# Filler identity matmuls on TensorE in the idle stretches at the start of the MoE phase (routing and slot assignment)

A Trainium2 kernel in raw Bass, reviewed for correctness before it was run.

## The reference

~~~python
import math
import jax, jax.numpy as jnp
from jax import lax
import numpy as np
D_MODEL = 1024
BATCH = 1
SEQ = 256
DEPTH = 2
DN_ALPHA = (2 * DEPTH) ** 0.25
DN_BETA = (8 * DEPTH) ** -0.25
LN_EPS = 1e-5
CONV_WIDTH = D_MODEL // 2
CONV_GROUPS = 8
CONV_TAPS = 3
LRU_WIDTH = D_MODEL // 2
LRU_HEADS = 8
LRU_HEAD_DIM = LRU_WIDTH // LRU_HEADS
LRU_CONV_TAPS = 4
LRU_C = 8.0
L0_IN_COLS = 3 * CONV_WIDTH + 2 * LRU_WIDTH
N_HEADS = 16
HEAD_DIM = 64
N_KV_GROUPS = 4
HEADS_PER_GROUP = N_HEADS // N_KV_GROUPS
KV_WIDTH = N_KV_GROUPS * HEAD_DIM
CMP_STRIDE = 16
CMP_BLOCK = 2 * CMP_STRIDE
CMP_HIDDEN = 256
SEL_BLOCK = 64
N_SEL = 16
WINDOW = 512
Q_BLOCK = 128
ROPE_THETA = 10000.0
L1_IN_COLS = N_HEADS * HEAD_DIM + 6 * KV_WIDTH + 3 * N_HEADS
FORCE = 1e4
NEG = -1e30
TINY = 1e-30
N_GROUPS = 4
EXPERTS_PER_GROUP = 8
N_EXPERTS = N_GROUPS * EXPERTS_PER_GROUP
TOP_K = 2
EXPERT_FF = 512
MOE_BLOCK = 256
kernel_name = "hybrid_conv_rglru_nsa_hiermoe_deepnorm"
F32 = jnp.float32
def _layernorm(x, g, b):
    xf = x.astype(F32)
    mu = jnp.mean(xf, -1, keepdims=True)
    var = jnp.mean(jnp.square(xf - mu), -1, keepdims=True)
    y = (xf - mu) * lax.rsqrt(var + LN_EPS)
    return (y * g.astype(F32) + b.astype(F32)).astype(x.dtype)
def _causal_dwconv(x, w):
    taps, S = w.shape[0], x.shape[1]
    xp = jnp.pad(x, ((0, 0), (taps - 1, 0), (0, 0)))
    y = xp[:, 0:S] * w[0]
    for k in range(1, taps):
        y = y + xp[:, k:k + S] * w[k]
    return y
def _rglru(xc, w_a, b_a, w_x, b_x, lam):
    Bn, S, C = xc.shape
    xh = xc.reshape(Bn, S, LRU_HEADS, LRU_HEAD_DIM)
    r = jax.nn.sigmoid((jnp.einsum('bshi,hij->bshj', xh, w_a).reshape(Bn, S, C) + b_a).astype(F32))
    i = jax.nn.sigmoid((jnp.einsum('bshi,hij->bshj', xh, w_x).reshape(Bn, S, C) + b_x).astype(F32))
    log_a = -LRU_C * r * jax.nn.softplus(-lam.astype(F32))
    a = jnp.exp(log_a)
    mult = jnp.sqrt(jnp.maximum(-jnp.expm1(2.0 * log_a), 0.0))
    u = mult * i * xc.astype(F32)
    def comb(left, right):
        a1, b1 = left
        a2, b2 = right
        return a1 * a2, a2 * b1 + b2
    _, h = lax.associative_scan(comb, (a, u), axis=1)
    return h.astype(xc.dtype)
def _even_mixer(x, w_in, conv_w, lru_conv_w, lru_conv_b, w_a, b_a, w_x, b_x, lam, w_out):
    z = x @ w_in
    W = CONV_WIDTH
    bg, cg, hc, gate, xl = jnp.split(z, [W, 2 * W, 3 * W, 3 * W + LRU_WIDTH], axis=-1)
    y_conv = bg * _causal_dwconv(cg * hc, conv_w)
    xc = _causal_dwconv(xl, lru_conv_w) + lru_conv_b
    y_lru = _rglru(xc, w_a, b_a, w_x, b_x, lam) * jax.nn.gelu(gate)
    return jnp.concatenate([y_conv, y_lru], axis=-1) @ w_out
def _rope(x, cos, sin):
    xf = x.astype(F32)
    x1, x2 = jnp.split(xf, 2, axis=-1)
    c = cos[None, :, None, :]
    s = sin[None, :, None, :]
    return jnp.concatenate([x1 * c - x2 * s, x2 * c + x1 * s], axis=-1).astype(x.dtype)
def _masked_softmax(s, mask):
    s = jnp.where(mask, s, NEG)
    s = s - jnp.max(s, axis=-1, keepdims=True)
    p = jnp.exp(s) * mask
    return p / jnp.maximum(jnp.sum(p, axis=-1, keepdims=True), TINY)
def _compress(k, pe, w1, w2):
    Bn, S, G, dk = k.shape
    ch = k.reshape(Bn, S // CMP_STRIDE, CMP_STRIDE, G, dk)
    blocks = jnp.concatenate([ch[:, :-1], ch[:, 1:]], axis=2)
    blocks = blocks + pe[None, None, :, None, :]
    flat = blocks.transpose(0, 1, 3, 2, 4).reshape(Bn, blocks.shape[1], G, CMP_BLOCK * dk)
    return jax.nn.gelu(flat @ w1) @ w2
def _nsa_mixer(x, w_in, cmp_k_pe, cmp_k_w1, cmp_k_w2, cmp_v_pe, cmp_v_w1, cmp_v_w2, w_out):
    Bn, S, _ = x.shape
    G, R, dk = N_KV_GROUPS, HEADS_PER_GROUP, HEAD_DIM
    z = x @ w_in
    qd = N_HEADS * HEAD_DIM
    cuts = [qd + j * KV_WIDTH for j in range(7)]
    q, kc, vc, ks, vs, kw, vw, gl = jnp.split(z, cuts, axis=-1)
    q = q.reshape(Bn, S, N_HEADS, dk)
    kc, vc, ks, vs, kw, vw = [t.reshape(Bn, S, G, dk) for t in (kc, vc, ks, vs, kw, vw)]
    pos = jnp.arange(S, dtype=F32)
    inv = ROPE_THETA ** (-jnp.arange(0, dk, 2, dtype=F32) / dk)
    ang = pos[:, None] * inv[None, :]
    cos, sin = jnp.cos(ang), jnp.sin(ang)
    q = _rope(q, cos, sin)
    kc = _rope(kc, cos, sin)
    ks = _rope(ks, cos, sin)
    kw = _rope(kw, cos, sin)
    gates = jax.nn.sigmoid(gl.astype(F32)).reshape(Bn, S, G, R, 3)
    kcmp = _compress(kc, cmp_k_pe, cmp_k_w1, cmp_k_w2)
    vcmp = _compress(vc, cmp_v_pe, cmp_v_w1, cmp_v_w2)
    n_cmp = kcmp.shape[1]
    n_slc = S // SEL_BLOCK
    n_top = min(N_SEL, n_slc)
    ksb = ks.reshape(Bn, n_slc, SEL_BLOCK, G, dk).transpose(0, 3, 1, 2, 4)
    vsb = vs.reshape(Bn, n_slc, SEL_BLOCK, G, dk).transpose(0, 3, 1, 2, 4)
    kwp = jnp.pad(kw, ((0, 0), (WINDOW, 0), (0, 0), (0, 0)))
    vwp = jnp.pad(vw, ((0, 0), (WINDOW, 0), (0, 0), (0, 0)))
    c_start = jnp.arange(n_cmp) * CMP_STRIDE
    j_idx = jnp.arange(n_slc)
    j_start = j_idx * SEL_BLOCK
    overlap = ((c_start[:, None] < j_start[None, :] + SEL_BLOCK)
               & (c_start[:, None] + CMP_BLOCK > j_start[None, :])).astype(F32)
    scale = HEAD_DIM ** -0.5
    bidx = jnp.arange(Bn)[:, None, None, None]
    gidx = jnp.arange(G)[None, :, None, None]
    def block(qi):
        qs = qi * Q_BLOCK
        t = qs + jnp.arange(Q_BLOCK)
        qb = lax.dynamic_slice_in_dim(q, qs, Q_BLOCK, 1).reshape(Bn, Q_BLOCK, G, R, dk)
        gb = lax.dynamic_slice_in_dim(gates, qs, Q_BLOCK, 1)
        s_c = jnp.einsum('bqgrd,bcgd->bgrqc', qb, kcmp).astype(F32) * scale
        m_c = (c_start + CMP_BLOCK - 1)[None, :] <= t[:, None]
        p_c = _masked_softmax(s_c, m_c)
        o_c = jnp.einsum('bgrqc,bcgd->bqgrd', p_c.astype(x.dtype), vcmp)
        imp = jnp.einsum('bgrqc,cj->bgqj', p_c, overlap)
        bt = t // SEL_BLOCK
        forced = ((j_idx[None, :] == 0) | (j_idx[None, :] == bt[:, None])
                  | (j_idx[None, :] == bt[:, None] - 1))
        future = j_idx[None, :] > bt[:, None]
        imp = jnp.where(forced, FORCE, jnp.where(future, -FORCE, imp))
        _, sel = lax.top_k(imp, n_top)
        ksel = ksb[bidx, gidx, sel]
        vsel = vsb[bidx, gidx, sel]
        s_s = jnp.einsum('bqgrd,bgqnkd->bgrqnk', qb, ksel).astype(F32) * scale
        kpos = sel[..., None] * SEL_BLOCK + jnp.arange(SEL_BLOCK)
        m_s = (kpos <= t[None, None, :, None, None]).reshape(Bn, G, 1, Q_BLOCK, n_top * SEL_BLOCK)
        p_s = _masked_softmax(s_s.reshape(Bn, G, R, Q_BLOCK, n_top * SEL_BLOCK), m_s)
        p_s = p_s.reshape(Bn, G, R, Q_BLOCK, n_top, SEL_BLOCK).astype(x.dtype)
        o_s = jnp.einsum('bgrqnk,bgqnkd->bqgrd', p_s, vsel)
        kwb = lax.dynamic_slice_in_dim(kwp, qs, WINDOW + Q_BLOCK, 1)
        vwb = lax.dynamic_slice_in_dim(vwp, qs, WINDOW + Q_BLOCK, 1)
        wpos = qs - WINDOW + jnp.arange(WINDOW + Q_BLOCK)
        m_w = ((wpos[None, :] <= t[:, None]) & (wpos[None, :] > t[:, None] - WINDOW)
               & (wpos[None, :] >= 0))
        s_w = jnp.einsum('bqgrd,bkgd->bgrqk', qb, kwb).astype(F32) * scale
        p_w = _masked_softmax(s_w, m_w).astype(x.dtype)
        o_w = jnp.einsum('bgrqk,bkgd->bqgrd', p_w, vwb)
        o = gb[..., 0:1] * o_c + gb[..., 1:2] * o_s + gb[..., 2:3] * o_w
        return o.astype(x.dtype).reshape(Bn, Q_BLOCK, N_HEADS * dk)
    out = lax.map(block, jnp.arange(S // Q_BLOCK))
    out = out.transpose(1, 0, 2, 3).reshape(Bn, S, N_HEADS * dk)
    return out @ w_out
def _hier_moe(x, w_rg, b_rg, w_re, b_re, w_gate, w_up, w_down):
    Bn, S, D = x.shape
    T = Bn * S
    xf = x.reshape(T, D)
    tok_ar = jnp.arange(T)
    lg = (xf @ w_rg).astype(F32) + b_rg.astype(F32)
    pg = jax.nn.softmax(lg, axis=-1)
    g_star = jnp.argmax(lg, axis=-1)
    p_grp = pg[tok_ar, g_star][:, None]
    le = ((xf @ w_re).astype(F32) + b_re.astype(F32)).reshape(T, N_GROUPS, EXPERTS_PER_GROUP)
    pe = jax.nn.softmax(le[tok_ar, g_star], axis=-1)
    v, idx = lax.top_k(pe, TOP_K)
    w = p_grp * v / jnp.sum(v, axis=-1, keepdims=True)
    e = g_star[:, None] * EXPERTS_PER_GROUP + idx
    A = T * TOP_K
    e_flat = e.reshape(A)
    w_flat = w.reshape(A)
    tok = jnp.repeat(tok_ar, TOP_K)
    order = jnp.argsort(e_flat)
    e_s, tok_s, w_s = e_flat[order], tok[order], w_flat[order]
    counts = jnp.bincount(e_flat, length=N_EXPERTS)
    starts = jnp.cumsum(counts) - counts
    padded = (counts + MOE_BLOCK - 1) // MOE_BLOCK * MOE_BLOCK
    pad_end = jnp.cumsum(padded)
    pad_start = pad_end - padded
    dest = pad_start[e_s] + jnp.arange(A) - starts[e_s]
    n_blocks = -(-A // MOE_BLOCK) + N_EXPERTS
    P = n_blocks * MOE_BLOCK
    xs = jnp.zeros((P, D), x.dtype).at[dest].set(xf[tok_s])
    block_e = jnp.minimum(jnp.searchsorted(pad_end, jnp.arange(n_blocks) * MOE_BLOCK, side='right'),
                          N_EXPERTS - 1)
    def expert_block(args):
        xb, eb = args
        h = jax.nn.silu(xb @ w_gate[eb]) * (xb @ w_up[eb])
        return h @ w_down[eb]
    ys = lax.map(expert_block, (xs.reshape(n_blocks, MOE_BLOCK, D), block_e)).reshape(P, D)
    y = jnp.zeros((T, D), x.dtype).at[tok_s].add(ys[dest] * w_s[:, None].astype(x.dtype))
    return y.reshape(Bn, S, D)
def _moe_params(key, prefix):
    k = jax.random.split(key, 7)
    D = D_MODEL
    return {
        prefix + "router_group_w": jax.random.normal(k[0], (D, N_GROUPS), F32) * D ** -0.5,
        prefix + "router_group_b": jax.random.normal(k[1], (N_GROUPS,), F32) * 0.01,
        prefix + "router_expert_w": jax.random.normal(k[2], (D, N_EXPERTS), F32) * D ** -0.5,
        prefix + "router_expert_b": jax.random.normal(k[3], (N_EXPERTS,), F32) * 0.01,
        prefix + "expert_w_gate": jax.random.normal(k[4], (N_EXPERTS, D, EXPERT_FF), F32) * D ** -0.5,
        prefix + "expert_w_up": jax.random.normal(k[5], (N_EXPERTS, D, EXPERT_FF), F32) * D ** -0.5,
        prefix + "expert_w_down": jax.random.normal(k[6], (N_EXPERTS, EXPERT_FF, D), F32)
        * (EXPERT_FF ** -0.5 * DN_BETA),
    }
def _ln_params(key, prefix):
    k1, k2 = jax.random.split(key)
    return {prefix + "_g": 1.0 + 0.02 * jax.random.normal(k1, (D_MODEL,), F32),
            prefix + "_b": 0.02 * jax.random.normal(k2, (D_MODEL,), F32)}
def setup_inputs(seed: int = 0) -> dict:
    key = jax.random.key(seed)
    ks = jax.random.split(key, 32)
    D = D_MODEL
    p = {}
    p["x"] = jax.random.normal(ks[0], (BATCH, SEQ, D), F32)
    p["l0_w_in"] = jax.random.normal(ks[1], (D, L0_IN_COLS), F32) * D ** -0.5
    p["l0_conv_w"] = jax.random.normal(ks[2], (CONV_TAPS, CONV_WIDTH), F32) * CONV_TAPS ** -0.5
    p["l0_lru_conv_w"] = jax.random.normal(ks[3], (LRU_CONV_TAPS, LRU_WIDTH), F32) * LRU_CONV_TAPS ** -0.5
    p["l0_lru_conv_b"] = jax.random.normal(ks[4], (LRU_WIDTH,), F32) * 0.01
    p["l0_lru_w_a"] = jax.random.normal(ks[5], (LRU_HEADS, LRU_HEAD_DIM, LRU_HEAD_DIM), F32) * LRU_HEAD_DIM ** -0.5
    p["l0_lru_b_a"] = jax.random.normal(ks[6], (LRU_WIDTH,), F32) * 0.01
    p["l0_lru_w_x"] = jax.random.normal(ks[7], (LRU_HEADS, LRU_HEAD_DIM, LRU_HEAD_DIM), F32) * LRU_HEAD_DIM ** -0.5
    p["l0_lru_b_x"] = jax.random.normal(ks[8], (LRU_WIDTH,), F32) * 0.01
    u = jax.random.uniform(ks[9], (LRU_WIDTH,), F32, minval=0.9, maxval=0.999)
    a0 = u ** (1.0 / LRU_C)
    p["l0_lru_lambda"] = jnp.log(a0) - jnp.log1p(-a0)
    p["l0_w_out"] = jax.random.normal(ks[10], (CONV_WIDTH + LRU_WIDTH, D), F32) * (D ** -0.5 * DN_BETA)
    p.update(_ln_params(ks[11], "l0_ln1"))
    p.update(_moe_params(ks[12], "l0_"))
    p.update(_ln_params(ks[13], "l0_ln2"))
    ones_kv = jnp.ones((KV_WIDTH,), F32)
    beta_kv = jnp.full((KV_WIDTH,), DN_BETA, F32)
    col_scale = jnp.concatenate([jnp.ones((N_HEADS * HEAD_DIM,), F32), ones_kv, beta_kv, ones_kv, beta_kv,
                                 ones_kv, beta_kv, jnp.ones((3 * N_HEADS,), F32)])
    p["l1_w_in"] = jax.random.normal(ks[14], (D, L1_IN_COLS), F32) * (D ** -0.5) * col_scale[None, :]
    p["l1_cmp_k_pe"] = jax.random.normal(ks[15], (CMP_BLOCK, HEAD_DIM), F32) * 0.02
    p["l1_cmp_k_w1"] = jax.random.normal(ks[16], (CMP_BLOCK * HEAD_DIM, CMP_HIDDEN), F32) * (CMP_BLOCK * HEAD_DIM) ** -0.5
    p["l1_cmp_k_w2"] = jax.random.normal(ks[17], (CMP_HIDDEN, HEAD_DIM), F32) * CMP_HIDDEN ** -0.5
    p["l1_cmp_v_pe"] = jax.random.normal(ks[18], (CMP_BLOCK, HEAD_DIM), F32) * 0.02
    p["l1_cmp_v_w1"] = jax.random.normal(ks[19], (CMP_BLOCK * HEAD_DIM, CMP_HIDDEN), F32) * (CMP_BLOCK * HEAD_DIM) ** -0.5
    p["l1_cmp_v_w2"] = jax.random.normal(ks[20], (CMP_HIDDEN, HEAD_DIM), F32) * CMP_HIDDEN ** -0.5
    p["l1_w_out"] = jax.random.normal(ks[21], (N_HEADS * HEAD_DIM, D), F32) * (D ** -0.5 * DN_BETA)
    p.update(_ln_params(ks[22], "l1_ln1"))
    p.update(_moe_params(ks[23], "l1_"))
    p.update(_ln_params(ks[24], "l1_ln2"))
    return p
def reference(x,
              l0_w_in, l0_conv_w, l0_lru_conv_w, l0_lru_conv_b, l0_lru_w_a, l0_lru_b_a, l0_lru_w_x,
              l0_lru_b_x, l0_lru_lambda, l0_w_out, l0_ln1_g, l0_ln1_b,
              l0_router_group_w, l0_router_group_b, l0_router_expert_w, l0_router_expert_b,
              l0_expert_w_gate, l0_expert_w_up, l0_expert_w_down, l0_ln2_g, l0_ln2_b,
              l1_w_in, l1_cmp_k_pe, l1_cmp_k_w1, l1_cmp_k_w2, l1_cmp_v_pe, l1_cmp_v_w1, l1_cmp_v_w2,
              l1_w_out, l1_ln1_g, l1_ln1_b,
              l1_router_group_w, l1_router_group_b, l1_router_expert_w, l1_router_expert_b,
              l1_expert_w_gate, l1_expert_w_up, l1_expert_w_down, l1_ln2_g, l1_ln2_b):
    mixers = (
        lambda h: _even_mixer(h, l0_w_in, l0_conv_w, l0_lru_conv_w, l0_lru_conv_b, l0_lru_w_a, l0_lru_b_a,
                              l0_lru_w_x, l0_lru_b_x, l0_lru_lambda, l0_w_out),
        lambda h: _nsa_mixer(h, l1_w_in, l1_cmp_k_pe, l1_cmp_k_w1, l1_cmp_k_w2, l1_cmp_v_pe, l1_cmp_v_w1,
                             l1_cmp_v_w2, l1_w_out),
    )
    norms1 = ((l0_ln1_g, l0_ln1_b), (l1_ln1_g, l1_ln1_b))
    norms2 = ((l0_ln2_g, l0_ln2_b), (l1_ln2_g, l1_ln2_b))
    moes = ((l0_router_group_w, l0_router_group_b, l0_router_expert_w, l0_router_expert_b,
             l0_expert_w_gate, l0_expert_w_up, l0_expert_w_down),
            (l1_router_group_w, l1_router_group_b, l1_router_expert_w, l1_router_expert_b,
             l1_expert_w_gate, l1_expert_w_up, l1_expert_w_down))
    for layer in range(DEPTH):
        x = _layernorm(DN_ALPHA * x + mixers[layer](x), *norms1[layer])
        x = _layernorm(DN_ALPHA * x + _hier_moe(x, *moes[layer]), *norms2[layer])
    return x
_drawn_inputs = setup_inputs
def setup_inputs(seed=0):
    import zlib
    import numpy as np
    out = dict(_drawn_inputs(seed))
    spreads = {}
    factors = {'l0_lru_conv_b': 7.359,
     'l0_lru_b_a': 64.0,
     'l0_lru_b_x': 64.0,
     'l0_router_group_b': 8.0,
     'l0_router_expert_b': 25.598,
     'l1_cmp_k_pe': 31.119,
     'l1_cmp_k_w1': 5.682,
     'l1_cmp_k_w2': 4.39,
     'l1_cmp_v_pe': 23.327,
     'l1_router_group_b': 64.0,
     'l1_router_expert_b': 31.259,
     'l1_ln2_g': 8.158,
     'l1_ln2_b': 7.805,
     'l0_ln2_g': 2.708}
    for name, (base, spread) in spreads.items():
        noise = np.random.default_rng([zlib.crc32(name.encode()), seed]).standard_normal(out[name].shape)
        drawn = base * np.exp(spread * noise) if base else spread * noise
        out[name] = __import__('jax').numpy.asarray(drawn.astype(out[name].dtype))
    for name, factor in factors.items():
        out[name] = (out[name] * factor).astype(out[name].dtype)
    return out
~~~

## The kernel before

This version passed the check below.

Parts that the change does not touch are left out, as marked.

~~~python
import concourse.bass as bass
from concourse import mybir
from contextlib import ExitStack
SEQ, D, FF, NE, NG = 256, 1024, 512, 32, 4
CW = 512
KT = D // 128
NT = SEQ // 128
WIN = 64
NSLOT = 2 * SEQ
NPAD = NSLOT + WIN
NWIN = SEQ // WIN
ALPHA = (2 * 2) ** 0.25
LN_EPS = 1e-5
NH, DK, NKV = 16, 64, 4
NBLK = SEQ // 16 - 1
NB = NBLK + 1
SCALE = DK ** -0.5
TINY = 1e-30
RING = 9
GL = 48
L0_COLS = [4 * CW, 3 * CW, CW, 2 * CW, 0]
L0_UNITS = 7
L1_UNITS = 9
MIX_BASE = [0, L0_UNITS + 3 * NE]
EXP_BASE = [L0_UNITS, L0_UNITS + 3 * NE + L1_UNITS]
L1_COLS = [2, 3, 4, 0, 1]
C_ID, C_UP, C_ONE, C_CAUS, C_IOTA, C_EPS, C_ROW, C_ALPHA = 0, 128, 256, 384, 512, 1024, 1025, 1026
N_CONST = 1154
A_ROPE, A_CMPA, A_CMPM, A_OWN, N_ATT = 0, 128, 160, 192, 200
P_CONV, P_LCONV, P_LCB, P_BA, P_BX, P_LAM = 0, 12, 28, 32, 36, 40
N_PARAM = 44
def program(nc, a, out):
    f32, i32, u32 = mybir.dt.float32, mybir.dt.int32, mybir.dt.uint32
    ALU, ACT, AX = mybir.AluOpType, mybir.ActivationFunctionType, mybir.AxisListType
    ctx = ExitStack()
    with ctx:
        def sb(name, shape, dt=f32):
            return ctx.enter_context(nc.sbuf_tensor(name, shape, dt))
        def sem(name):
            return ctx.enter_context(nc.semaphore(name))
# ... lines 41 to 60 left out
        bank = [ctx.enter_context(nc.psum_tensor(f"bank{i}", [128, 512], f32)) for i in range(8)]
        def w_(lo, n, parts=128, p0=0):
            return work[p0:p0 + parts, lo:lo + n]
        ident, upper, ones = cst[:, C_ID:C_ID + 128], cst[:, C_UP:C_UP + 128], cst[:, C_ONE:C_ONE + 128]
        causal, iota = cst[:, C_CAUS:C_CAUS + 128], cst[:, C_IOTA:C_IOTA + 512]
        catt = w_(12320, N_ATT)
# ... lines 67 to 118 left out
        P = w_(10752, 1536).rearrange("p (n s) -> p n s", n=3)
# ... lines 120 to 122 left out
        GB = [2048, 9600]
        S = {n: sem(n) for n in (
# ... lines 125 to 137 left out
        UNITS = 24
# ... lines 139 to 143 left out
        BLOCK_END = [3, 7, 15, 23]
        PT = [ring[:, (MIX_BASE[1] + 5 + i) % RING, :] for i in range(2)]
        GATHER = [0, 1, 7, 2, 3, 0, 1, 7]
# ... lines 147 to 169 left out
        def _(sp):
# ... lines 171 to 175 left out
            def expert_srcs(L, e):
# ... lines 177 to 179 left out
                return [w[bass.ds(e, 1)].rearrange("o (k p) c -> p (o k) c", p=128) for w in (g, u, d)]
            sp.dma_start(ident, a["consts"][:, C_ID:C_ID + 128]).then_inc(S["ident_loaded"], 16)
            sp.dma_start(x_tok[:, :, :], a["x"][0].rearrange("(t p) d -> p t d", p=128)).then_inc(S["x_loaded"], 16)
            for L in range(2):
# ... lines 184 to 222 left out
                                             (S["pv_done"], 4) if m < 7 else (S["resid_ps"], 8 + m - 4)))
                        load(n, src)
                def expert_loads(e, r):
                    for k, src in enumerate(expert_srcs(L, e)):
                        used = ("gu_done", "gu_done", "down_done")[k]
                        sp.wait_ge(S[used], NE * L + e - 2)
                        load(EXP_BASE[L] + 3 * r + k, src)
                with sp.Fori(0, 9) as i:
                    for r in range(3):
                        e = sp.snap(i * 3 + 3 + r)
                        expert_loads(e, r)
                for e in (30, 31):
                    expert_loads(e, e % 3)
                sp.wait_ge(S["offs_ready"], L + 1)
                most = sp.value_load(mxi[0:1, 0:1], min_val=0, max_val=SEQ)
                with sp.If(most > WIN):
                    v = ovf[L]
                    sp.wait_ge(S["down_done"], NE * L + NE - 1)
                    def again(e):
                        srcs = expert_srcs(L, e)
                        if not (type(e) is int and e == 0):
                            sp.wait_ge(v["down"], e * (NWIN - 1))
                        for k, src in enumerate(srcs):
                            dst = ring[:, slot_of(EXP_BASE[L] + k), :].rearrange("p (k c) -> p k c", k=src.shape[1])
                            sp.dma_start(dst, src).then_inc(v[("gate_in", "up_in", "down_in")[k]], 16)
                    again(0)
                    with sp.Fori(1, NE) as e:
                        again(sp.snap(e + 0))
                    sp.wait_ge(v["down"], NE * (NWIN - 1))
            for t in range(NT):
                for h in range(2):
                    sp.wait_ge(S[("x_half", "x_ready")[h]], 6 + t + 1)
                    cs = slice(512 * h, 512 * h + 512)
                    sp.dma_start(out[0, 128 * t:128 * (t + 1), cs], x_tok[:, t, cs]).then_inc(S["out_done"], 16)
            sp.wait_ge(S["out_done"], 64)
        @block.gpsimd
        def _(pool):
            pool.memset(xl[:, :, 0:3], 0.0).then_inc(S["pads_zeroed"], 1)
            pool.memset(cghc[:, :, 0:2], 0.0).then_inc(S["pads_zeroed"], 1)
            def bcast(src, n):
                return src.rearrange("(o n) -> o n", o=1).to_broadcast([128, n])
            def load_gb(L, which):
                g, b = gb_view(L, which)
                k = f"l{L}_ln{which + 1}"
                pool.dma_start(g, bcast(a[k + "_g"], D)).then_inc(S[("gb1_loaded", "gb2_loaded")[which]], 16)
                pool.dma_start(b, bcast(a[k + "_b"], D)).then_inc(S[("gb1_loaded", "gb2_loaded")[which]], 16)
            for L in range(2):
                if L == 1:
                    pool.wait_ge(S["x_ready"], 4)
                    pool.dma_start(glw, a["l1_w_in"][:, 2560:2608].rearrange("(k p) c -> p k c", p=128)).then_inc(S["l1small_loaded"], 16)
                    for u in range(2):
                        pool.dma_start(w2k[:, :, 64 * u:64 * u + 64], a["l1_cmp_k_w2"].rearrange("(m p) c -> p m c", p=128)).then_inc(S["l1small_loaded"], 16)
                    pool.dma_start(w2v, a["l1_cmp_v_w2"].rearrange("(m p) c -> p m c", p=128)).then_inc(S["l1small_loaded"], 16)
                    pool.dma_start(pe_, a["pe"]).then_inc(S["l1small_loaded"], 16)
                    pool.dma_start(catt, a["att_consts"]).then_inc(S["l1small_loaded"], 16)
                    pool.wait_ge(S["ct_ps"], 4)
                    for n in range(2):
                        pool.memset(blk[n][:, :, :, NBLK], 0.0).then_inc(S["blk_zeroed"], 1)
                    pool.wait_ge(S["blk_ready"], 2)
                    pool.memset(kcbd, 0.0).then_inc(S["kc_zeroed"], 1)
                    pool.wait_ge(S["z1_done"], 10)
                    pool.wait_ge(S["kc_zeroed"], 1)
                    for u in range(2):
                        if u:
                            pool.wait_ge(S["kpad_zeroed"], 1)
                        pool.memset(kpad[64 - 64 * u:128 - 64 * u, :, u], 0.0).then_inc(S["kpad_zeroed"], 1)
                    pool.wait_ge(S["kpad_zeroed"], 2)
                    for n in range(UNITS):
                        k = 4 if n < 8 else 2
                        pool.wait_ge(S["rs_ready"], n + 1)
                        pv = P[:, n % 3, :].rearrange("p (k s) -> p k s", k=k)
                        pool.tensor_tensor(pv, pv, arec[:, n % 3, 0:k].unsqueeze(2).to_broadcast([128, k, 512 // k]),
                                           ALU.mult).then_inc(S["p_scaled"], 1)
                if L == 0:
                    pool.wait_ge(S["ylru_ready"], 4)
                else:
                    pool.wait_ge(S["qT_ps"], 4)
                    pool.wait_ge(S["sc_cmp"], 2)
                load_gb(L, 0)
                pool.dma_start(wr, a[f"wr{L}"].rearrange("(k p) n -> p k n", p=128)).then_inc(S["router_loaded"], 16)
                pool.dma_start(rbias[:, :], bcast(a[f"br{L}"], 36)).then_inc(S["rbias_loaded"], 16)
                pool.wait_ge(S["resid_ps"], 8 * L + 4)
                load_gb(L, 1)
                pool.wait_ge(S["x_ready"], 4 * L + 2)
                pool.wait_ge(S["router_ps"], L + 1)
                pool.memset(xsT[:, :, NSLOT:NPAD], 0.0).then_inc(S["pads_zeroed"], 1)
                for h in range(2):
                    pool.wait_ge(*((S["pads_zeroed"], 3 + L) if h == 0 else (S["sel_zeroed"], 2 * L + 1)))
                    pool.memset(sel[h][64 - 64 * h:128 - 64 * h, :], 0.0).then_inc(S["sel_zeroed"], 1)
                pool.wait_ge(S["gather_ps"], 10 * (L + 1))
                pool.wait_ge(S["gather_act"], 5 * (L + 1))
                pool.wait_ge(S["gather_dve"], 5 * (L + 1))
                pool.wait_ge(S["pads_zeroed"], 3 + L)
                pool.wait_ge(S["offs_ready"], L + 1)
                def window(i, s):
                    off = pool.value_load(offi[0:1, bass.ds(i, 1)], min_val=0, max_val=NSLOT)
                    return lambda: pool.tensor_copy(xw, xsT[:, :, bass.ds(off, WIN)]).then_inc(s, 1)
                window(1, S["xw_ready"])()
                with pool.Fori(2, NE) as e:
                    copy = window(e, S["xw_ready"])
                    pool.wait_ge(S["gu_done"], e + NE * L)
                    copy()
                pool.wait_ge(S["gu_done"], NE * (L + 1))
                most = pool.value_load(mxi[0:1, 0:1], min_val=0, max_val=SEQ)
                with pool.If(most > WIN):
                    with pool.Fori(0, NE) as e:
                        for w in range(1, NWIN):
                            window(e + NE * w, ovf[L]["xw"])()
                            pool.wait_ge(ovf[L]["gu"], e * (NWIN - 1) + w)
        @block.tensor
        def _(pe):
            mm, tr = nc.tensor.matmul, nc.tensor.transpose
            def unit(n, k=KT):
                pe.wait_ge(full[slot_of(n)], arrived(n))
                return ring[:, slot_of(n), :].rearrange("p (k c) -> p k c", k=k)
            def transpose_x(t, count):
                for hf in range(2):
                    pe.wait_ge(S[("x_half", "x_ready")[hf]], count)
                    for c in range(4):
                        last = tr(bank[4 + 2 * t + hf][:, 128 * c:128 * c + 128],
                                  x_tok[:, t, 512 * hf + 128 * c:512 * hf + 128 * c + 128], ident)
                    last.then_inc(S["xT_ps"], 1)
            def project_out(L, src, t, h, ks=range(KT)):
                w = unit(MIX_BASE[L] + (5 if L == 0 else 7) + h)
                for k in ks:
                    last = mm(resid(2 * L, t, h), src[t][:, k, :], w[:, k, :], start=(k == 0), stop=(k == KT - 1))
                if ks[-1] == KT - 1:
                    last.then_inc(S["resid_ps"], 1)
            def mixer0():
                pe.wait_ge(S["x_loaded"], 16)
                for t in range(NT):
                    for hf in range(2):
                        for c in range(4):
                            last = tr(bank[2 * t + hf][:, 128 * c:128 * c + 128],
                                      x_tok[:, t, 512 * hf + 128 * c:512 * hf + 128 * c + 128], ident)
                        last.then_inc(S["x0T_ps"], 1)
                pe.wait_ge(S["unit0_half"], 16)
                pe.wait_ge(S["x0T_act"], 2)
                for k in range(KT):
                    if k == 4:
                        pe.wait_ge(S["x0T_dve"], 2)
                        w = unit(0)
                    else:
                        w = ring[:, 0, :].rearrange("p (k c) -> p k c", k=KT)
                    for m in range(4):
                        last = mm(bank[4 + m][:, 0:256], w[:, k, 128 * m:128 * m + 128], xT0[:, k, :], start=(k == 0), stop=(k == KT - 1))
                        if k == KT - 1 and m % 2:
                            last.then_inc(S["z0_done"], 1)
                for u in range(1, 5):
                    w = unit(u)
                    if u >= 3:
                        pe.wait_ge(S["z0_act"], 2 * (u - 1))
                    for m in range(4):
                        for k in range(KT):
                            last = mm(bank[2 * (u % 2) + m // 2][:, 256 * (m % 2):256 * (m % 2) + 256],
                                      w[:, k, 128 * m:128 * m + 128], xT0[:, k, :], start=(k == 0), stop=(k == KT - 1))
                        if m % 2:
                            last.then_inc(S["z0_done"], 1)
                    if u == 1:
                        pe.wait_ge(S["wbd_loaded"], 16)
                        pe.wait_ge(S["xc_ready"], 4)
                        for g in range(8):
                            last = mm(bank[4 + g // 2][:, 256 * (g % 2):256 * (g % 2) + 256], wbd[:, g, :], xc[:, g % 4, :],
                                      start=True, stop=True)
                            if g % 2:
                                last.then_inc(S["gate_ps"], 1)
                pe.wait_ge(S["ylru_ready"], 4)
                pe.wait_ge(S["z0_dve"], 4)
                for t in range(NT):
                    for h in range(2):
                        if t and h:
                            transpose_x(0, 1)
                        project_out(0, [yT[:, :, 128 * u:128 * u + 128] for u in range(NT)], t, h)
            def mixer1():
                for t in range(NT):
                    transpose_x(t, 3 + t)
                pe.wait_ge(S["xT_evac"], 4 * 2)
                def project_in(c, t):
                    w = unit(MIX_BASE[1] + c)
                    if c >= 2:
                        pe.wait_ge(S["z1_evac"], 2 * (c - 2) + t + 1)
                    for k in range(KT):
                        last = mm(bank[2 * (c % 2) + t][:, :], xT1[:, k, 128 * t:128 * t + 128], w[:, k, :],
                                  start=(k == 0), stop=(k == KT - 1))
                    last.then_inc(S["z1_done"], 1)
                def turn_c(n):
                    for t in range(NT):
                        if n == 0:
                            pe.wait_ge(S["kdup_done"], t + 1)
                            pe.wait_ge(S["z1_evac"], t + 1)
                        else:
                            pe.wait_ge(S["ct_evac"], t + 1)
                        for g in range(NKV):
                            last = tr(bank[5 + t][:, 128 * g:128 * g + 128], kd[:, n, t].rearrange("p g u d -> p g (u d)")[:, g, :], ident)
                        last.then_inc(S["ct_ps"], 1)
                def turn_q(t, x, b):
                    for j in range(4):
                        last = tr(bank[b][:, 128 * j:128 * j + 128], qz[:, t, x, j].rearrange("p u d -> p (u d)"), ident)
                    last.then_inc(S["qT_ps"], 1)
                project_in(0, 0)
                project_in(0, 1)
                project_in(1, 0)
                project_in(1, 1)
                pe.wait_ge(S["l1small_loaded"], 96)
                for k in range(KT):
                    last = mm(bank[4][0:GL, 0:SEQ], glw[:, k, :], xT1[:, k, :], start=(k == 0), stop=(k == KT - 1))
                last.then_inc(S["gl_done"], 1)
                turn_c(0)
                project_in(2, 0)
                pe.wait_ge(S["gT_ready"], 1)
                for t in range(NT):
                    last = tr(bank[4][:, 256 + 64 * t:256 + 64 * t + GL], gT[:, 128 * t:128 * t + 128], ident[0:GL, 0:GL])
                last.then_inc(S["gl_done"], 1)
                project_in(2, 1)
                turn_c(1)
                project_in(3, 0)
                project_in(3, 1)
                for b in range(2):
                    pe.wait_ge(S["ct_evac"], 4)
                    pe.wait_ge(S["z1_rope"], 4 + 2 * b)
                    for x in range(2):
                        for t in range(NT):
                            last = tr(bank[5 + b][:, 256 * x + 128 * t:256 * x + 128 * t + 128], krot[:, b, t, x], ident)
                    last.then_inc(S["kT_ps"], 1)
                project_in(4, 0)
                project_in(4, 1)
                w1 = [unit(MIX_BASE[1] + 5 + n, 16) for n in range(2)]
                pe.wait_ge(S["blk_ready"], 2)
                for k in range(16):
                    for n in range(2):
                        last = mm(bank[7][64 * n:64 * n + 64, 0:256], blk[n][:, k].rearrange("p g b -> p (g b)"), w1[n][:, k, :],
                                  start=(k == 0), stop=(k == 15))
                last.then_inc(S["cmp1_done"], 1)
                for t in range(NT):
                    pe.wait_ge(S["z1_rope"], 7 + t)
                    turn_q(t, 0, 2 + t)
                pe.wait_ge(S["cmp1_gelu"], 1)
                for m in range(2):
                    last = tr(bank[7][:, 256 + 128 * m:384 + 128 * m], hc[:, 128 * m:128 * m + 128], ident)
                last.then_inc(S["hc_ps"], 1)
                def compress():
                    pe.wait_ge(S["hc_evac"], 3)
                    pe.wait_ge(S["kpad_ready"], 2)
                    for m in range(2):
                        mm(bank[5][:, 0:64], w2k[:, m, :], hk[:, m, :], start=(m == 0), stop=(m == 1))
                    for x in range(2):
                        for m in range(2):
                            last = mm(bank[5][:, 64 + 64 * x:128 + 64 * x], hx[:, m, x, :], w2v[:, m, :], start=(m == 0), stop=(m == 1))
                    last.then_inc(S["cmp2_done"], 1)
                def scores(n):
                    t, x, j, us = unit_of(n)
                    N = 512 // len(us)
                    if n == 0:
                        pe.wait_ge(S["z1_evac"], 10)
                        pe.wait_ge(S["kpad_ready"], 4)
                        pe.wait_ge(S["qT_evac"], 2)
                    if n == 4:
                        pe.wait_ge(S["qT_evac"], 4)
                    if n >= 3:
                        pe.wait_ge(S["p_exp"], n - 2)
                    for i, u in enumerate(us):
                        last = mm(bank[n % 3][:, N * i:N * i + N], qT[:, t, x, j], kpad[:, x, u, :, 0:128 * (t + 1)], start=True, stop=True)
                    last.then_inc(S["sc_done"], 1)
                def turn(n):
                    if n >= 2:
                        pe.wait_ge(S["pt_evac"], n - 1)
                    if n < 2:
                        pe.wait_ge(S["qT_evac"], 4)
                    pe.wait_ge(S["p_scaled"], n + 1)
                    for i in range(4):
                        last = tr(bank[3 + n % 2][:, 128 * i:128 * i + 128], P[:, n % 3, 128 * i:128 * i + 128], ident)
                    last.then_inc(S["pt_ps"], 1)
                def values(B):
                    t, x = B // 2, B % 2
                    pe.wait_ge(S["pt_evac"], BLOCK_END[B] + 1)
                    if B == 0:
                        pe.wait_ge(S["vbd_ready"], 2)
                        pe.wait_ge(S["kc_evac"], 2)
                    if B >= 2:
                        pe.wait_ge(S["o_evac"], B - 1)
                    ob = bank[5 + x]
                    if t == 0:
                        pt = PT[x][:, 0:2048].rearrange("p (j u b q) -> p u b j q", j=4, u=2, b=2)
                    else:
                        pt = PT[x].rearrange("p (j u b q) -> p u b j q", j=4, u=2, b=4)
                    parts = 2 * (t + 1)
                    def add(i, first=False, end=False):
                        for u in range(2):
                            last = mm(ob[64 * u:64 * u + 64, :], vv[:, i % (t + 1), i // (t + 1), 2 * x + u, :], pt[:, u, i],
                                      start=first, stop=end)
                        return last
                    for i in range(parts - 1):
                        add(i, first=(i == 0))
                    if B == 0:
                        pe.wait_ge(S["pcT_evac"], 1)
                    for j in range(4):
                        for u in range(2):
                            mm(ob[64 * u:64 * u + 64, 128 * j:128 * j + 128], vbd[:, x, 2 * j + u, :], pcT[:, t, x, :], start=False, stop=False)
                    add(parts - 1, end=True).then_inc(S["pv_done"], 1)
                scores(0)
                scores(1)
                scores(2)
                compress()
                for t in range(NT):
                    pe.wait_ge(S["z1_rope"], 9 + t)
                    if t == 0:
                        pe.wait_ge(S["gl_evac"], 4)
                    else:
                        pe.wait_ge(S["qT_evac"], 2)
                    turn_q(t, 1, 4 - t)
                def scores_c(t):
                    pe.wait_ge(S["qT_evac"], 3 + t)
                    pe.wait_ge(S["kc_evac"], 2)
                    for x in range(2):
                        for j in range(4):
                            lo = 32 * (8 * t + 4 * x + j)
                            last = mm(bank[7][:, lo:lo + 32], qT[:, t, x, j], kcbd[:, x].rearrange("p u c -> p (u c)"), start=True, stop=True)
                    last.then_inc(S["sc_cmp"], 1)
                for n in range(UNITS):
                    if n + 3 < UNITS:
                        scores(n + 3)
                    if n == 0:
                        scores_c(0)
                    turn(n)
                    if n == 1:
                        scores_c(1)
                    if n == 4:
                        pe.wait_ge(S["pc_ready"], 1)
                        for t in range(NT):
                            for x in range(2):
                                last = tr(bank[7][:, 256 * t + 128 * x:256 * t + 128 * x + 128],
                                          pc[:, t, 8 * x:8 * x + 8].rearrange("p h c -> p (h c)"), ident)
                        last.then_inc(S["pcT_ps"], 1)
                    if n == 5:
                        values(0)
                    if n > 5 and n - 1 in BLOCK_END:
                        values(BLOCK_END.index(n - 1))
                    if n >= UNITS - 4:
                        pe.wait_ge(S["o_evac"], 2)
                        m = n - (UNITS - 4)
                        project_out(1, oT, 0, 0, range(2 * m, 2 * m + 2))
                values(3)
                project_out(1, oT, 0, 1)
                pe.wait_ge(S["o_evac"], 4)
                project_out(1, oT, 1, 0)
                transpose_x(0, 5)
                project_out(1, oT, 1, 1)
            def moe(L):
                for t in range(NT):
                    if t:
                        transpose_x(t, 4 * L + t + 1)
                    pe.wait_ge(S["router_loaded"], 16 * (L + 1))
                    pe.wait_ge(S["xT_evac"], 4 * (2 * L) + 2 * t + 2)
                    for k in range(KT):
                        last = mm(bank[0][:, 64 * t:64 * t + 36], moe_xT[:, k, 128 * t:128 * t + 128], wr[:, k, :],
                                  start=(k == 0), stop=(k == KT - 1))
                last.then_inc(S["router_ps"], 1)
                am = rt[:, 256:320].rearrange("p (t e) -> p t e", t=NT)
                pe.wait_ge(S["assign_ready"], L + 1)
                mm(bank[1][:, 0:64], upper, am.rearrange("p t e -> p (t e)"), start=True, stop=False)
                mm(bank[1][:, 32:64], ones, am[:, 0, :], start=False, stop=True)
                mm(bank[1][:, 64:96], ones, am[:, 0, :], start=True, stop=False)
                mm(bank[1][:, 64:96], ones, am[:, 1, :], start=False, stop=True).then_inc(S["pos_ps"], 1)
                pe.wait_ge(S["pick_ready"], 2 * L + 1)
                for c in range(KT):
                    for t in range(NT):
                        last = mm(bank[2 + c // 4][:, 128 * (c % 4):128 * (c % 4) + 128], x_tok[:, t, 128 * c:128 * c + 128],
                                  pick[:, t, 0:128], start=(t == 0), stop=(t == NT - 1))
                    if c % 4 == 3:
                        last.then_inc(S["gather_ps"], 1)
                def gather(c):
                    for t in range(NT):
                        last = mm(bank[GATHER[c]][:, 0:384], x_tok[:, t, 128 * c:128 * c + 128], pick[:, t, 128:512],
                                  start=(t == 0), stop=(t == NT - 1))
                    last.then_inc(S["gather_ps"], 1)
                pe.wait_ge(S["pick_ready"], 2 * L + 2)
                gather(0)
                gather(1)
                def gate_up(wg, wu, s, window=xw):
                    for k in range(KT):
                        mm(bank[4][0:64, :], window[:, k, :], wg[:, k, :], start=(k == 0), stop=(k == KT - 1))
                        last = mm(bank[4][64:128, :], window[:, k, :], wu[:, k, :], start=(k == 0), stop=(k == KT - 1))
                    last.then_inc(s, 1)
                def turn(s):
                    for c in range(4):
                        last = tr(bank[5][:, 128 * c:128 * c + 128], gu[:, 128 * c:128 * c + 128], ident)
                    last.then_inc(s, 1)
                def down(wd, hin, s):
                    for k in range(4):
                        mm(bank[6][0:64, :], hin[:, k, :], wd[:, k, 0:512], start=(k == 0), stop=(k == 3))
                        last = mm(bank[6][64:128, :], hin[:, k, :], wd[:, k, 512:1024], start=(k == 0), stop=(k == 3))
                    last.then_inc(s, 1)
                def scatter(s, end=False, extra=False):
                    for t in range(NT):
                        for h in range(2):
                            last = mm(bank[2 * t + h][:, :], sel[h][:, 128 * t:128 * t + 128], yw, start=False, stop=end,
                                      skip_group_check=extra)
                            if end:
                                last.then_inc(S["resid_ps"], 1)
                    if not end:
                        last.then_inc(s, 1)
                def arrive(n0, i, k):
                    pe.wait_ge(full[slot_of(n0)], i * 16 + arrived(n0))
                    return ring[:, slot_of(n0), :].rearrange("p (k c) -> p k c", k=k)
                def expert_in(e, r, i):
                    pe.wait_ge(S["xw_ready"], e + (NE - 1) * L)
                    wg, wu = [arrive(EXP_BASE[L] + 3 * r + k, i, KT) for k in range(2)]
                    gate_up(wg, wu, S["gu_done"])
                def expert_turn(e):
                    pe.wait_ge(S["gu_evac"], e + (NE * L + 1))
                    turn(S["turn_done"])
                def expert_down(e, r, i):
                    pe.wait_ge(S["h_ready"], e + (NE * L + 1))
                    down(arrive(EXP_BASE[L] + 3 * r + 2, i, 4), hT, S["down_done"])
                def expert_out(e, end=False):
                    pe.wait_ge(S["y_evac"], e + (NE * L + 1))
                    pe.wait_ge(S["sel_ready"], e + (NE * L + 1))
                    scatter(S["sc_out"], end)
                pe.wait_ge(S["gather_act"], 5 * L + 1)
                pe.wait_ge(S["gather_dve"], 5 * L + 1)
                gate_up(arrive(EXP_BASE[L], 0, KT), arrive(EXP_BASE[L] + 1, 0, KT), S["gu_done"], xsT[:, :, 0:WIN])
                gather(2)
                gather(3)
                expert_turn(0)
                gather(4)
                pe.wait_ge(S["gather_act"], 5 * L + 2)
                gather(5)
                expert_down(0, 0, 0)
                pe.wait_ge(S["gather_dve"], 5 * L + 2)
                gather(6)
                pe.wait_ge(S["gather_act"], 5 * L + 3)
                gather(7)
                pe.wait_ge(S["gather_dve"], 5 * L + 3)
                pe.wait_ge(S["gather_act"], 5 * L + 4)
                for n in range(2):
                    for c in range(2):
                        for t in range(NT):
                            last = mm(bank[2 + n][:, 256 * c + 128 * t:256 * c + 128 * t + 128],
                                      slotw[:, n, c, t:t + 1].to_broadcast([128, 128]), ident, start=True, stop=True)
                    last.then_inc(S["rows_ps"], 1)
                def alpha_x(t):
                    for h in range(2):
                        mm(bank[2 * t + h][:, :], alpha, x_tok[:, t, 512 * h:512 * h + 512], start=True, stop=False)
                pe.wait_ge(S["gather_dve"], 5 * L + 4)
                pe.wait_ge(S["gather_act"], 5 * (L + 1))
                alpha_x(0)
                expert_in(1, 1, 0)
                expert_turn(1)
                pe.wait_ge(S["rows_evac"], 2 * (L + 1))
                alpha_x(1)
                expert_down(1, 1, 0)
                expert_in(2, 2, 0)
                expert_out(0)
                expert_turn(2)
                expert_out(1)
                with pe.Fori(0, 9) as i:
                    for r in range(3, 6):
                        expert_in(i * 3 + r, r, i)
                        expert_down(i * 3 + (r - 1), r - 1, i)
                        expert_turn(i * 3 + r)
                        expert_out(i * 3 + (r - 1))
                expert_in(30, 30, 0)
                expert_down(29, 29, 0)
                expert_turn(30)
                expert_out(29)
                expert_down(30, 30, 0)
                expert_in(31, 31, 0)
                expert_turn(31)
                expert_out(30)
                pe.wait_ge(S["h_ready"], NE * (L + 1))
                most = pe.value_load(mxi[0:1, 0:1], min_val=0, max_val=SEQ)
                with pe.If(most > WIN):
                    v = ovf[L]
                    wg, wu = [ring[:, slot_of(EXP_BASE[L] + k), :].rearrange("p (k c) -> p k c", k=KT) for k in range(2)]
                    wd = ring[:, slot_of(EXP_BASE[L] + 2), :].rearrange("p (k c) -> p k c", k=4)
                    with pe.Fori(0, NE) as e:
                        for n in ("gate_in", "up_in", "down_in"):
                            pe.wait_ge(v[n], e * 16 + 16)
                        for w in range(1, NWIN):
# ... lines 702 to 709 left out
                            pe.wait_ge(v["sel"], 2 * c)
                            scatter(v["out"], extra=True)
                expert_down(31, 31, 0)
                expert_out(31, end=True)
            pe.wait_ge(S["ident_loaded"], 16)
            mixer0()
# ... lines 716 to 720 left out
        def _(act):
# ... lines 722 to 769 left out
            def mixer1():
# ... lines 771 to 832 left out
                def exps(n):
                    k = 4 if n < 8 else 2
                    W = 512 // k
# ... lines 836 to 944 left out
        def _(dve):
# ... lines 946 to 1191 left out
            def moe(L):
# ... lines 1193 to 1334 left out
                with dve.Fori(1, NE - 1) as e:
                    expert(e)
                expert(NE - 1, last=True)
                most = dve.value_load(mxi[0:1, 0:1], min_val=0, max_val=SEQ)
                with dve.If(most > WIN):
# ... lines 1340 to 1386 left out
def kernel(**inputs):
# ... lines 1388 to 1417 left out
    aps = {k: nc.dram_tensor("in_" + k, v.shape, mybir.dt.from_np(v.dtype), kind="ExternalInput").ap()
           for k, v in arrays.items()}
    out = nc.dram_tensor("out", (1, SEQ, D), mybir.dt.float32, kind="ExternalOutput").ap()
# ... lines 1421 to 1424 left out
~~~

## The change

While the second token tile is normalised and the router's choices are worked out, TensorE waits long enough for its clock to be throttled. The change adds `keep_clock(n)`, which issues n small identity-by-identity matmuls into a scratch region of PSUM bank 3. It is called before the second tile's transpose, after the router logits and after the position matmuls. The array should then be warm when the gathers and expert matmuls begin, and no result of the filler is ever used.

~~~diff
--- before.py
+++ after.py
@@ -334,8 +334,11 @@
             mm, tr = nc.tensor.matmul, nc.tensor.transpose
             def unit(n, k=KT):
                 pe.wait_ge(full[slot_of(n)], arrived(n))
                 return ring[:, slot_of(n), :].rearrange("p (k c) -> p k c", k=k)
+            def keep_clock(n):
+                for _ in range(n):
+                    mm(bank[3][:, 0:128], ident, ident, start=True, stop=True)
             def transpose_x(t, count):
                 for hf in range(2):
                     pe.wait_ge(S[("x_half", "x_ready")[hf]], count)
                     for c in range(4):
@@ -569,21 +572,24 @@
                 project_out(1, oT, 1, 1)
             def moe(L):
                 for t in range(NT):
                     if t:
+                        keep_clock(8)
                         transpose_x(t, 4 * L + t + 1)
                     pe.wait_ge(S["router_loaded"], 16 * (L + 1))
                     pe.wait_ge(S["xT_evac"], 4 * (2 * L) + 2 * t + 2)
                     for k in range(KT):
                         last = mm(bank[0][:, 64 * t:64 * t + 36], moe_xT[:, k, 128 * t:128 * t + 128], wr[:, k, :],
                                   start=(k == 0), stop=(k == KT - 1))
                 last.then_inc(S["router_ps"], 1)
+                keep_clock(14)
                 am = rt[:, 256:320].rearrange("p (t e) -> p t e", t=NT)
                 pe.wait_ge(S["assign_ready"], L + 1)
                 mm(bank[1][:, 0:64], upper, am.rearrange("p t e -> p (t e)"), start=True, stop=False)
                 mm(bank[1][:, 32:64], ones, am[:, 0, :], start=False, stop=True)
                 mm(bank[1][:, 64:96], ones, am[:, 0, :], start=True, stop=False)
                 mm(bank[1][:, 64:96], ones, am[:, 1, :], start=False, stop=True).then_inc(S["pos_ps"], 1)
+                keep_clock(10)
                 pe.wait_ge(S["pick_ready"], 2 * L + 1)
                 for c in range(KT):
                     for t in range(NT):
                         last = mm(bank[2 + c // 4][:, 128 * (c % 4):128 * (c % 4) + 128], x_tok[:, t, 128 * c:128 * c + 128],
~~~

## The check

The check is the build for the chip, then a run in the instruction-level simulator with its race detector on. The run must end, and the outputs must be finite and agree with the reference within bounds. The ways it can end:

A. it passes
B. a data race: two accesses to the same memory (SBUF, PSUM or DRAM) that nothing orders, a PSUM bank conflict among them
C. a semaphore race: a wait that different increments can meet, or an increment or clear that is not ordered with a wait and can change what the wait sees
D. deadlock or hang: instructions wait on each other for ever, whether the build finds the cycle, the simulator stops, or the run times out
E. NaN or inf turns up in an output or on the way
F. wrong values: finite, but they differ from the reference by more than the check allows
G. a read of memory that was never written or still holds another tile's data, or an access out of bounds
H. the build refuses the kernel: no space, an operand or instruction that the hardware rules do not allow, or a check of the builder such as low-precision accumulation
I. the chip stops the program with an error

## The review, before the run

The Trainium skill's TensorE page says an idle window of about 3.4 µs returns the array to half clock, so the aim is sound. The filler has no semaphore of its own. Correctness depends on bank 3 holding nothing live, and having no pending reader, at each of the three call sites in both layers.

**Operands.** `ident` is covered by `pe.wait_ge(S["ident_loaded"], 16)` and stays constant. A 128×128 fp32 product fills 512 bytes per partition of one bank. Shape and dtype match the existing uses of `ident`.

**Semaphore counts.** `keep_clock` neither waits nor increments. `last.then_inc(S["router_ps"], 1)` stands before the call, so `last` is still the router matmul. `pos_ps` is attached before the third call. No count moves, so no new deadlock or semaphore race appears.

**Accumulation groups.** Every filler is `start=True, stop=True`. The preceding groups in bank 3 are closed. The later first gather restarts its columns, and `alpha_x(1)` restarts bank 3 before any scatter. No has_written state leaks.

**Third call, after `pos_ps`.** Bank 0 holds logits and bank 1 holds positions, and neither is touched. The next use of bank 3 is the gather `bank[2 + c // 4]`, also on TensorE and later in program order. Its readers wait on `gather_ps`. Safe.

**Second call, after `router_ps`.** PE has already passed `transpose_x(1, ...)`, which waits on `x_half` and `x_ready` for tile 1. Tile 1's layernorm has therefore finished with its residual banks. Safe.

**First call, `if t: keep_clock(8)` before `transpose_x(t, 4 * L + t + 1)`.** This one runs before the waits that show tile 1's layernorm is done. In layer 0, PE's order is:
1. `project_out` for (0,0), (0,1) and (1,0).
2. `transpose_x(0, 1)`.
3. `project_out` for (1,1), which brings `resid_ps` to 4.
4. The waits `router_loaded` ≥ 16 and `xT_evac` ≥ 2, then eight router matmuls into bank 0.
5. Eight filler matmuls into bank 3.

The waits in step 4 concern router weights and tile 0's transposes from banks 4 and 5. Neither says that tile 1's residual has been read.

**Where tile 1's residual lives.** The body of `resid` is not shown, so the banks must be inferred.
- Banks 4 and 5 are excluded, because tile 0's transposes land there before tile 1's residual is consumed.
- Bank 0 is excluded, because tile 0's router matmuls land there.
- The MoE scatter puts its residual in `bank[2 * t + h]`, and the transposes use `bank[4 + 2 * t + hf]`, so banks 0–3 serve as residual and 4–7 as transposes.
- On that layout `resid(0, 1, 1)` is bank 3.

In layer 1, (0,0) must avoid banks 0–2, which hold scores, and 3–4, which hold turns; bank 7 fits. The first argument of `resid` may exist only for that exception, and then (1,1) is bank 3 there too.

**Consequence.** The filler would overwrite columns 0–127 of the tile 1, half 1 projection just after it is produced, while another engine is still to read it for the layernorm. That engine waits on `resid_ps`, which orders its read after the projection. Nothing orders the filler after that read. The existing guard, `pe.wait_ge(S[("x_half", "x_ready")[hf]], count)`, comes only after the filler. The race detector should report this before values are compared. Without a report, tile 1 would normalise identity entries in place of the projection, and the values would be wrong.

**What could save it.** `resid` might use another layout, such as banks 7, 0, 1, 2, in both layers. Alternatively, the engine that raises `xT_evac` for tile 0 might already have read bank 3. The second is unlikely, because tile 0's transposes are ready before the (1,1) projection ends.

**Least trusted place:** the first `keep_clock(8)`, between tile 0's router matmuls and tile 1's transpose.

Chances: A 22%, B 66%, C 1%, D 1%, E 1%, F 6%, G 1%, H 2%, I 0%.

Forecast: B

## The result

The version failed with a data race.

~~~text
PsumBankConflict: PSUM bank conflict (core 0): DVE READ(bank3) and the earlier PE WRITE(bank3) both use PSUM bank 3, partitions 0-31, and nothing orders them: the earlier instruction is PE instruction #234 and engine DVE is only synchronized with PE instructions through #224. Two engines may not access one 2048-byte PSUM bank within the same 32-partition quadrant at the same time, reads included and whether or not their bytes overlap (here partitions 0-127 on PE and 0-127 on DVE): the bank is one single-ported RAM per partition and the hardware does not arbitrate. On trn2 the NEFF runs to completion and NRT reports TRAINIUM_NC_ERROR_TYPE_PSUM_COLLISION (NRT_EXEC_COMPLETED_WITH_ERR, code 1004), a colliding read can return corrupted data and a colliding Activation or DVE write is mostly dropped; measured for every pairing of a PE write, an Activation read or write and a DVE read or write in one block, clean across quadrants and across banks. Order the two with a semaphore wait, or put them on different banks. (neuron-cc's scheduler fences such pairs, in a pass concourse does not run; Tile serializes the accesses to each PSUM bank.)
Prior Instruction I-963 :  PE Matmult out=[dt.float32@bank3_set:[[512, 128], [1, 128]]] in=[dt.float32@cst_set:[[1154, 128], [1, 128]], dt.float32@cst_set:[[1154, 128], [1, 128]]] start_tensor_calc=True stop_tensor_calc=True tile_size=(128, 128) tile_position=(0, 0) 
Current Instruction I-3505 : DVE TensorScalarPtr wait:S[resid_ps]>=4 out=[dt.float32@x_tok_set+1536:[[2048, 128], [1, 512]]] in=[dt.float32@x_tok_set+1536:[[2048, 128], [1, 512]], 1.4142135623730951, dt.float32@bank3_set:[[512, 128], [1, 512]]] op0=AluOpType.mult reverse0=False op1=AluOpType.add reverse1=False apply_transpose=False is_tensor_scalar_addr=False is_scalar_tensor_tensor=True is_tensor_tensor_scan=False negate_second_output=False  update:S[dve_step]++1
~~~

## The repair

A later version passed the same check. Against the failing version:

~~~diff
--- before.py
+++ after.py
@@ -331,19 +331,19 @@
                             pool.wait_ge(ovf[L]["gu"], e * (NWIN - 1) + w)
         @block.tensor
         def _(pe):
             mm, tr = nc.tensor.matmul, nc.tensor.transpose
             def unit(n, k=KT):
                 pe.wait_ge(full[slot_of(n)], arrived(n))
                 return ring[:, slot_of(n), :].rearrange("p (k c) -> p k c", k=k)
             def keep_clock(n):
                 for _ in range(n):
-                    mm(bank[3][:, 0:128], ident, ident, start=True, stop=True)
+                    mm(bank[6][:, 0:128], ident, ident, start=True, stop=True)
             def transpose_x(t, count):
                 for hf in range(2):
                     pe.wait_ge(S[("x_half", "x_ready")[hf]], count)
                     for c in range(4):
                         last = tr(bank[4 + 2 * t + hf][:, 128 * c:128 * c + 128],
                                   x_tok[:, t, 512 * hf + 128 * c:512 * hf + 128 * c + 128], ident)
                     last.then_inc(S["xT_ps"], 1)
             def project_out(L, src, t, h, ks=range(KT)):
                 w = unit(MIX_BASE[L] + (5 if L == 0 else 7) + h)
@@ -567,34 +567,34 @@
                 values(3)
                 project_out(1, oT, 0, 1)
                 pe.wait_ge(S["o_evac"], 4)
                 project_out(1, oT, 1, 0)
                 transpose_x(0, 5)
                 project_out(1, oT, 1, 1)
             def moe(L):
                 for t in range(NT):
                     if t:
-                        keep_clock(8)
+                        keep_clock(0)
                         transpose_x(t, 4 * L + t + 1)
                     pe.wait_ge(S["router_loaded"], 16 * (L + 1))
                     pe.wait_ge(S["xT_evac"], 4 * (2 * L) + 2 * t + 2)
                     for k in range(KT):
                         last = mm(bank[0][:, 64 * t:64 * t + 36], moe_xT[:, k, 128 * t:128 * t + 128], wr[:, k, :],
                                   start=(k == 0), stop=(k == KT - 1))
                 last.then_inc(S["router_ps"], 1)
-                keep_clock(14)
+                keep_clock(0)
                 am = rt[:, 256:320].rearrange("p (t e) -> p t e", t=NT)
                 pe.wait_ge(S["assign_ready"], L + 1)
                 mm(bank[1][:, 0:64], upper, am.rearrange("p t e -> p (t e)"), start=True, stop=False)
                 mm(bank[1][:, 32:64], ones, am[:, 0, :], start=False, stop=True)
                 mm(bank[1][:, 64:96], ones, am[:, 0, :], start=True, stop=False)
                 mm(bank[1][:, 64:96], ones, am[:, 1, :], start=False, stop=True).then_inc(S["pos_ps"], 1)
-                keep_clock(10)
+                keep_clock(0)
                 pe.wait_ge(S["pick_ready"], 2 * L + 1)
                 for c in range(KT):
                     for t in range(NT):
                         last = mm(bank[2 + c // 4][:, 128 * (c % 4):128 * (c % 4) + 128], x_tok[:, t, 128 * c:128 * c + 128],
                                   pick[:, t, 0:128], start=(t == 0), stop=(t == NT - 1))
                     if c % 4 == 3:
                         last.then_inc(S["gather_ps"], 1)
                 def gather(c):
                     for t in range(NT):
~~~

## Which parts matter

Each of these was run through the same check:

- only the part of the repair at lines 340 to 340 (from `mm(bank[3][:, 0:128], ident, ident, start=True, stop=True)`) of the failing version: passed the check
- only the part of the repair at lines 576 to 576 (from `keep_clock(8)`) of the failing version: passed the check
- only the part of the repair at lines 584 to 584 (from `keep_clock(14)`) of the failing version: failed with a data race, as before
- only the part of the repair at lines 591 to 591 (from `keep_clock(10)`) of the failing version: failed with a data race, as before

## Why

**The fault.** Three places meet. The filler writes a fixed bank: `mm(bank[3][:, 0:128], ident, ident, start=True, stop=True)`. The first call, `keep_clock(8)`, stands before `transpose_x(t, 4 * L + t + 1)`. In layer 0, bank 3 still holds the last mixer projection at that point, and nothing ensures that VectorE has read it.

The message identifies the reader. Its output and first input are `x_tok_set+1536`. One token tile takes 1024 elements of an `x_tok` row and one half takes 512, so 1536 is tile 1, half 1. The instruction multiplies by 1.4142135623730951 (`ALPHA`) and adds all 512 columns of bank 3. It is therefore the residual addition before tile 1's layernorm, and it waits on `S[resid_ps]>=4`.

**Order on TensorE in layer 0:**
1. `project_out` for (1,1) finishes in bank 3 and brings `resid_ps` to 4.
2. `moe(0)` with t = 0 waits for `router_loaded` ≥ 16 and `xT_evac` ≥ 4·0 + 0 + 2 = 2. It then issues eight router matmuls into bank 0.
3. With t = 1, `keep_clock(8)` writes bank 3.
4. Only then does `transpose_x(1, 2)` wait on `x_half` and `x_ready`.

VectorE's wait orders its read after step 1. The tool's "only synchronized with PE instructions through #224" fits the matmul that carries the fourth `resid_ps` increment. The reported write, #234, has `cst_set` for both inputs, so it is a filler. The waits in step 2 concern router weights and tile 0's transposes. Nothing makes step 3 wait for the read.

The race detector reported the missing order. In that run the filler came before the read, so the projection was already lost in columns 0–127 of that half.

**What the runs of parts decide.**
- `keep_clock(0)` in place of `keep_clock(8)`, alone, passed. It removes the unordered write. The calls with 14 and 10 still wrote bank 3 in that run and were clean. By then TensorE has passed the tile 1 waits inside `transpose_x`.
- `bank[6]` in place of `bank[3]`, alone, passed with all three counts unchanged.
- Zeroing only the 14, or only the 10, failed as before. Those two lines have nothing to do with the fault.

**Why bank 6 is a cure.** By the printed code, and provided that the hidden `resid` does not place a projection there, bank 6 has no unread contents at any of the three calls.
- First call, layer 0: its last contents were LRU gate products, and `ylru_ready` ≥ 4 was awaited before the projections.
- First call, layer 1: its last contents were `values(3)`, and `o_evac` ≥ 4 was awaited.
- Later calls: it holds tile 1's half 0 transposes, and the router matmuls for t = 1 first wait on `xT_evac` ≥ 4 in layer 0 or ≥ 12 in layer 1.

The full repair makes both changes and sets all three counts to 0, so it issues no filler at all. It also gives up what the change was for. Line 340 alone is a tested one-line repair that keeps the filler at all three calls.

**Not settled.** The body of `resid` is left out. The run stopped in layer 0, so whether layer 1 would race in the same way is not shown. No timing is shown, so neither the gain from the filler nor the reason for the zero counts is known. Moving the first call behind the `x_ready` wait would also order it after the read, if that semaphore is raised after the residual addition as its use suggests; not run.

## On a chip

Yes, it can do harm: by the code, a filler that lands before the read replaces 128 columns of tile 1's projection with identity entries, and the layernorm takes them in silently. If write and read overlap in time, the Trainium skill's PSUM page says that the hardware does not arbitrate, the run ends with status 1004 and the read can return wrong data. No chip run is shown, so which of these, if either, would occur is open.

## The review in hindsight

The forecast of B was right, and so were the mechanism and the call site. The deciding step was to ask, at each of the three calls, which wait proves bank 3's last reader finished: "This one runs before the waits that show tile 1's layernorm is done." The review then listed TensorE's order in layer 0 and saw that the waits on `router_loaded` and `xT_evac` say nothing of tile 1's residual.

The body of `resid` was left out, so the bank had to be deduced. The review excluded banks 4, 5 and 0 by their other writers, then took the layout `bank[2 * t + h]` from the scatter. The tool's message confirms bank 3 for tile 1, half 1 in layer 0. The review also cleared the second and third calls, and the run with only the first count at zero bears that out.

Its guess about layer 1, with bank 7 for the first projection, remains untested, and the forecast did not need it.

## What to carry to other kernels

An instruction whose result nobody reads is still a write: before adding filler work, find the last reader of its bank at every call site and the wait on the issuing engine that proves the reader is done. A wait that stands after the new instruction does not protect it, and a wait on another tile's progress need not prove anything for this one. One scratch bank can be safe at two call sites and unsafe at a third, so check each separately. Two engines on one PSUM bank and quadrant need an order even where their columns differ.
